# A change to a kernel

A Trainium2 kernel in raw Bass for eight cores. Each change is traced through the code before it is run; then its result is given, and at the end why.

## The inputs

From the reference program:

~~~python
D_MODEL = 1024
BATCH = 16
SEQ = 2048
DEPTH = 2
A_HEADS = 8
A_NOPE = 64
A_ROPE = 32
A_V = 64
A_Q_LORA = 256
A_KV_LORA = 128
ROPE_THETA = 10000.0
Q_BLOCK = 128
B_HEADS = 8
B_HEAD_DIM = 64
B_GROUPS = ((128, 1), (512, 4), (2048, 16))
C_HEADS = 8
C_KV_HEADS = 2
C_HEAD_DIM = 64
C_RADIUS = 128
N_BUCKETS = 32
MAX_DISTANCE = 1024
D_FF_DENSE = 2816
N_EXPERTS = 8
TOP_K = 2
D_FF_EXPERT = 3584
N_BRANCH = 3
EPS = 1e-6
NEG_INF = -1e30
A_COLS = A_Q_LORA + A_KV_LORA + A_ROPE
B_COLS = 3 * B_HEADS * B_HEAD_DIM
C_COLS = (C_HEADS + 2 * C_KV_HEADS) * C_HEAD_DIM
G_COLS = N_BRANCH * D_MODEL
IN_COLS = A_COLS + B_COLS + C_COLS + G_COLS
kernel_name = 'hybrid_gated_mla_dilated_swa_moe_encoder'
def setup_inputs(seed: int = 0) -> dict:
    key = jax.random.key(seed)
    ks = iter(jax.random.split(key, 32))
    n_dense = (DEPTH + 1) // 2
    n_moe = DEPTH // 2
    L = DEPTH
    def nrm(shape, scale):
        return jax.random.normal(next(ks), shape, jnp.float32) * scale
    def gain(shape):
        return 1.0 + nrm(shape, 0.05)
    return {
        'x': nrm((BATCH, SEQ, D_MODEL), 1.0),
        'norm1_g': gain((L, D_MODEL)),
        'w_in': nrm((L, D_MODEL, IN_COLS), D_MODEL ** -0.5),
        'q_norm_g': gain((L, A_Q_LORA)),
        'w_uq': nrm((L, A_Q_LORA, A_HEADS * (A_NOPE + A_ROPE)), A_Q_LORA ** -0.5),
        'kv_norm_g': gain((L, A_KV_LORA)),
        'w_ukv': nrm((L, A_KV_LORA, A_HEADS * (A_NOPE + A_V)), A_KV_LORA ** -0.5),
        'sink_logit': nrm((L, C_HEADS), 0.5),
        'rel_bias': nrm((N_BUCKETS, B_HEADS + C_HEADS), 0.5),
        'w_branch_a': nrm((L, A_HEADS * A_V, D_MODEL), (A_HEADS * A_V) ** -0.5),
        'w_branch_b': nrm((L, B_HEADS * B_HEAD_DIM, D_MODEL), (B_HEADS * B_HEAD_DIM) ** -0.5),
        'w_branch_c': nrm((L, C_HEADS * C_HEAD_DIM, D_MODEL), (C_HEADS * C_HEAD_DIM) ** -0.5),
        'w_out': nrm((L, D_MODEL, D_MODEL), D_MODEL ** -0.5),
        'norm2_g': gain((L, D_MODEL)),
        'ffn_w_gate': nrm((n_dense, D_MODEL, D_FF_DENSE), D_MODEL ** -0.5),
        'ffn_w_up': nrm((n_dense, D_MODEL, D_FF_DENSE), D_MODEL ** -0.5),
        'ffn_w_down': nrm((n_dense, D_FF_DENSE, D_MODEL), D_FF_DENSE ** -0.5),
        'router_w': nrm((n_moe, D_MODEL, N_EXPERTS), D_MODEL ** -0.5),
        'exp_w_gate': nrm((n_moe, N_EXPERTS, D_MODEL, D_FF_EXPERT), D_MODEL ** -0.5),
        'exp_w_up': nrm((n_moe, N_EXPERTS, D_MODEL, D_FF_EXPERT), D_MODEL ** -0.5),
        'exp_w_down': nrm((n_moe, N_EXPERTS, D_FF_EXPERT, D_MODEL), D_FF_EXPERT ** -0.5),
        'final_g': gain((D_MODEL,)),
    }
~~~

## The kernel

This version passes the check below. Parts that the changes do not touch are left out, as marked.

~~~python
import math
from contextlib import ExitStack
import numpy as np
import concourse.bass as bass
import concourse.mybir as mybir
from concourse.bass_utils import run_bass_kernel_spmd
F32 = mybir.dt.float32
BF16 = mybir.dt.bfloat16
I32 = mybir.dt.int32
AF = mybir.ActivationFunctionType
ALU = mybir.AluOpType
AX = mybir.AxisListType
S = 2048
D = 1024
KC = 8
NT = 4
TW = 512
# ... lines 18 to 20 left out
C0 = 1952
# ... lines 22 to 26 left out
GW = 2048
# ... lines 28 to 33 left out
NG = DFE // 512
# ... lines 35 to 45 left out
def _interval(ap):
# ... lines 47 to 50 left out
    lo = hi = ap.offset % ap.ap[0][0]
# ... lines 52 to 61 left out
class Prog:
# ... lines 63 to 78 left out
    def _new_sem(self, name):
        s = self.stack.enter_context(self.nc.semaphore(name))
        self.sems.append(s)
# ... lines 82 to 84 left out
        for (sp, lo, hi) in ivs:
# ... lines 86 to 137 left out
    def retire(self, groups):
        self.gen += 1
        for k in [k for k in self.state if k[0] in groups]:
            st = self.state.pop(k)
            for t in list(st[1]) + ([st[0]] if st[0] is not None else []):
                for (sp, lo, hi) in t[4]:
                    d = self.dead.setdefault(sp, {})
                    o = d.get((lo, hi, t[0]))
                    if o is None or o[1] < t[1]:
                        d[(lo, hi, t[0])] = t
    def op(self, eng, fn, reads=(), writes=(), aps=()):
        ivs = frozenset(v for v in map(_interval, aps) if v is not None)
        waits = self._deps(eng, reads, writes, ivs)
# ... lines 151 to 156 left out
        self.ops[eng].append((fn, waits, self.eng_sem[eng], 1))
        self._update(tok, reads, writes)
    def dma(self, eng, fn, slot, reads=(), writes=(), aps=()):
        ivs = frozenset(v for v in map(_interval, aps) if v is not None)
        waits = self._deps(eng, reads, writes, ivs)
        slot.count += 16
        tok = (slot.sem, slot.count, eng, True, ivs)
        self.ops[eng].append((fn, waits, slot.sem, 16))
        self._update(tok, reads, writes)
    def wait_all(self, eng, keys):
        waits = self._deps(eng, keys, ())
        self.ops[eng].append((None, waits, None, 0))
    def load_flags(self, aps, key):
        for eng in ENGS:
            waits = self._deps(eng, [key], ())
            for b, ap in aps:
                self.ops[eng].append((ap, waits, "flag", b))
# ... lines 174 to 222 left out
def _const_tables():
# ... lines 224 to 235 left out
    mult = np.zeros((16, 4, 512), np.float32)
# ... lines 237 to 240 left out
    mult = mult.reshape(16, GW)
    ident = np.eye(128, dtype=np.float32)
    return rope, oh, mult, ident
def build(nseq=NSEQ, dbg=None, stop=99, do_tables=True, xp=0, flags=()):
    nc = bass.Bass("TRN2", target_bir_lowering=False)
    def din(name, shape, dt=F32):
        return nc.dram_tensor(name, list(shape), dt, kind="ExternalInput").ap()
# ... lines 248 to 275 left out
    ebf_d = [nc.dram_tensor("ebf%d" % i, [NE * NG * 128, 4096], BF16, kind="Internal").ap() for i in range(3)]
# ... lines 277 to 280 left out
    gtab_d = nc.dram_tensor("gtab", [16, GW], BF16, kind="Internal").ap()
    tabb_d = nc.dram_tensor("tabb", [128, 8 * 640], BF16, kind="Internal").ap()
    tabc_d = nc.dram_tensor("tabc", [128, 8 * 384], BF16, kind="Internal").ap()
# ... lines 284 to 287 left out
    with ExitStack() as st:
        P = Prog(nc, st)
        def sb(name, shape, dt):
            return st.enter_context(nc.sbuf_tensor(name, list(shape), dt))
        xT = sb("xT", [128, KC, S], F32)
        hT = sb("hT", [128, KC, S], BF16)
        arena = sb("arena", [128, 49152], BF16)
        wx = sb("wx", [128, 7168], BF16)
# ... lines 296 to 303 left out
        psall = st.enter_context(nc.psum_tensor("ps", [128, 4096], F32))
        ps = [psall[:, i * 512:(i + 1) * 512] for i in range(8)]
        def cv(off, n, dt=BF16):
            if dt == BF16:
                return arena[:, off:off + n]
            return arena[:, off:off + 2 * n].bitcast(F32)
        slots = {}
        def slot(name):
            if name not in slots:
                slots[name] = Slot(P, name)
            return slots[name]
        PSK = [("PS", i) for i in range(8)]
        def mm(out, lhsT, rhs, start, stop, reads, writes):
            P.op("pe", lambda e: e.matmul(out, lhsT=lhsT, rhs=rhs, start=start, stop=stop), reads, writes, (lhsT, rhs))
        def tr(out, in_, reads, writes):
            P.op("pe", lambda e: e.transpose(out, in_, ident[:]), reads, writes, (in_,))
        def act(out, in_, func, reads, writes, scale=None, bias=None, accum=None):
            kw = {}
            if accum is not None:
                kw["accum_out"] = accum
            if scale is not None:
                kw["scale"] = scale
            if bias is not None:
                kw["bias"] = bias
            P.op("act", lambda e: e.activation(out=out, in_=in_, func=func, **kw), reads, writes, (out, in_) + ((accum,) if accum is not None else ()))
        def cp(eng, out, in_, reads, writes):
            if eng == "act":
                P.op("act", lambda e: e.activation(out=out, in_=in_, func=AF.Copy), reads, writes, (out, in_))
            else:
                P.op(eng, lambda e: e.tensor_copy(out=out, in_=in_), reads, writes, (out, in_))
        def tt(out, in0, in1, op, reads, writes, eng="dve"):
            P.op(eng, lambda e: e.tensor_tensor(out=out, in0=in0, in1=in1, op=op), reads, writes, (out, in0, in1))
# ... lines 336 to 348 left out
        def memset(eng, ap, val, writes):
            P.op(eng, lambda e: e.memset(ap, val), (), writes, (ap,))
        def dma(eng, out, in_, sl, reads, writes):
            P.dma(eng, lambda e: e.dma_start(out=out, in_=in_), sl, reads, writes, (out, in_))
# ... lines 353 to 361 left out
        def precast(n):
            for _ in range(n):
                if precast_todo:
                    w, r = precast_todo.pop(0)
                    src = exp_src[w][r * 128:(r + 1) * 128, :].rearrange("p (a c) -> (p a) c", c=2048)
                    dst = ebf_d[w][r * 128:(r + 1) * 128, :].rearrange("p (a c) -> (p a) c", c=2048)
# ... lines 368 to 381 left out
        U = 24576
# ... lines 383 to 387 left out
        R = U + 15872
# ... lines 389 to 426 left out
        def tables_load(h):
            for g, (w, off, back, at) in enumerate(TBG):
                row = (h + 8 * (g == 3)) * GW + g * 512 + 256
                src = bass.AP(gtab_d.tensor, row - back, [[1, 128], [1, w]])
                dma("sp", wx[:, at:at + w], src, slot("tbw%d" % g), [("D", "gtab", j) for j in range(4)], [("T", "tbw", g)])
        def tables_head(h):
            tbb = wx[:, 4640:5280]
            tbc = wx[:, 5280:5664]
            for g, (w, off, back, at) in enumerate(TBG):
                view = wx[:, at:at + w][:, w - 1::-1]
                out = tbc if g == 3 else tbb[:, off:off + w]
                if g == 0:
                    view = view.rearrange("p (a r) -> p r a", r=4)
                    out = out.rearrange("p (r a) -> p r a", r=4)
                cp("pool", out, view, [("T", "tbw", g)], [("T", "tb", g)])
            dma("sp", tabb_d[:, h * 640:(h + 1) * 640], tbb, slot("tabb"), [("T", "tb", g) for g in range(3)], [("D", "tabb", h)])
            dma("sp", tabc_d[:, h * 384:(h + 1) * 384], tbc, slot("tabc"), [("T", "tb", 3)], [("D", "tabc", h)])
        def attention(Q, K, V, scale, h, qkeys, kkeys, vkey, ychunk0, fillers=()):
# ... lines 445 to 448 left out
            fillers = list(fillers)
            nfill = len(fillers)
            steps = [(qt, k2) for qt in range(NT) for k2 in range(8)]
            queue = []
            done = 0
            def pv_one():
                b, k2, qt = queue.pop(0)
                ob = 4 + qt % 2
                for k in range(2):
                    mm(ps[ob][:, :], V[:, 2 * k2 + k, :], Pt[b][:, k * 512:(k + 1) * 512], k2 + k == 0, k2 == 7 and k == 1,
                       [("A", "Pt", b), vkey], [PSK[ob]])
                if k2 == 7:
                    qsl = slice(qt * TW, (qt + 1) * TW)
                    recip(rd[nr, :], ps[ob][dr, :], [PSK[ob]], [("W", "rd")])
                    tt(yT[nr, chunk, qsl], ps[ob][nr, :], rd[nr, :], ALU.mult, [PSK[ob], ("W", "rd")],
                       [("Y", chunk, qt, parity)] + YX)
            for si, (qt, k2) in enumerate(steps):
                b = si % 3
                s0 = 2 * (si % 2)
                for k in range(2):
                    kb = 2 * k2 + k
# ... lines 470 to 472 left out
                if si % 8 == 4 and h < 7:
                    P.wait_all("pool", [("A", "Pt", b)])
                    precast(1)
                queue.append((b, k2, qt))
                if len(queue) > 2:
                    pv_one()
                if done < nfill and done * len(steps) < (si + 1) * nfill:
                    fillers[done]()
                    done += 1
            while queue:
                pv_one()
        def early_a(l, part=None):
            rope = arena[:, 8192:12288].bitcast(F32)
            Wq = cv(R, 2048).rearrange("p (k h c) -> p k h c", k=2, h=8)
            Wkv = cv(R + 2048, 1024)
            Wa = cv(R + 3072, 3072).rearrange("p (k c) -> p k c", k=8)
            Wkpe = cv(R + 6144, 1024).rearrange("p (k c) -> p k c", k=8)
            Wvb = arena[:, 0:4096].rearrange("p (k c) -> p k c", k=8)
            win = w_in_d[l].rearrange("(k p) c -> p k c", p=128)
            if part != 1:
                dma("pool", Wa, win[:, :, 0:384], slot("Wa"), [], [("B", "Wa")])
                dma("pool", Wkpe[:, :, 0:96], win[:, :, 320:416], slot("Wkpe"), [], [("B", "Wkpe", 0)])
                dma("pool", Wkpe[:, :, 96:112], win[:, :, 400:416], slot("Wkpe"), [], [("B", "Wkpe", 1)])
                dma("pool", Wkpe[:, :, 112:128], win[:, :, 384:400], slot("Wkpe"), [], [("B", "Wkpe", 2)])
            if part != 0:
                dma("sp", rope, c_rope_d, slot("rope"), [], [("Y", "rope")])
                dma("pool", Wvb, win[:, :, B0 + 1024:B0 + 1536], slot("Wvb"), [], [("Y", "Wvb")])
                wuq = w_uq_d[l].rearrange("(k p) (h c) -> p k h c", p=128, h=8)
                for kc in range(2):
                    dma("pool", Wq[:, kc, :, 0:96], wuq[:, kc, :, :], slot("Wq%d" % kc), [], [("B", "Wq", 3 * kc + 0)])
# ... lines 503 to 509 stand in the diff
            sqA = arena[:, 18432:19968].rearrange("p (c t) -> p c t", c=3)
            sdA = arena[:, 19968:22016].bitcast(F32).rearrange("p (c t) -> p c t", c=2)
            kt1 = arena[:, 22016:23040].bitcast(F32)
            kt2 = arena[:, 23040:24064].bitcast(F32)
            Wq = cv(R, 2048).rearrange("p (k h c) -> p k h c", k=2, h=8)
            Wkv = cv(R + 2048, 1024)
            Wa = cv(R + 3072, 3072).rearrange("p (k c) -> p k c", k=8)
            Wkpe = cv(R + 6144, 1024).rearrange("p (k c) -> p k c", k=8)
            Wvb = arena[:, 0:4096].rearrange("p (k c) -> p k c", k=8)
            vst = [arena[:, 4096 + i * 768:4864 + i * 768] for i in range(2)]
            memset("pool", Vb[0][:, :, 64:128], 1.0, [("A", "V", 0)])
            memset("pool", Vb[1][:, :, 0:64], 1.0, [("A", "V", 1)])
            for i in range(2):
                memset("pool", vst[i].rearrange("p (q c) -> p q c", q=4)[:, :, 64:128], 1.0, [("Y", "vst1", i)])
            for t in range(NT):
                tsl = slice(t * TW, (t + 1) * TW)
                hk = [("H", kc, t) for kc in range(KC)]
                for c in range(3):
                    for kc in range(KC):
                        mm(ps[c][:, :], Wa[:, kc, c * 128:(c + 1) * 128], hT[:, kc, tsl], kc == 0, kc == KC - 1,
                           [("B", "Wa"), hk[kc]], [PSK[c]])
                for kc in range(KC):
                    mm(ps[3][:, :], Wkpe[:, kc, :], hT[:, kc, tsl], kc == 0, kc == KC - 1, [("B", "Wkpe", 0), ("B", "Wkpe", 1), ("B", "Wkpe", 2), hk[kc]], [PSK[3]])
                for c in range(3):
                    act(sqA[:, c, :], ps[c][:, :], AF.Square, [PSK[c]], [("Y", "sqA", c)])
# ... lines 535 to 561 left out
            def proj_chunks(h):
                hb = h % 2
                voff = 64 if hb else 0
                chunks = []
                def mk_t(t):
                    def f():
                        tsl = slice(t * TW, (t + 1) * TW)
                        for kc in range(2):
                            mm(ps[6][:, :], Wq[:, kc, h, :], qnT[:, kc, tsl], kc == 0, kc == 1,
                               [("B", "Wq", x) for x in range(3 * kc, 3 * kc + 3)] + [("Y", "qnT", kc, t)], [PSK[6]])
                        tt(Qb[hb][:, tsl], ps[6][:, :], rope[:, tsl], ALU.mult, [PSK[6], ("Y", "rope")], [("A", "Q", hb, t)])
                        mm(ps[7][0:64, :], Wkv[:, h * 128:h * 128 + 64], kvnT[:, tsl], True, True,
                           [("B", "Wkv"), ("Y", "kvnT", t)], [PSK[7]])
                        cp(EVAC, Kb[hb][0:64, tsl], ps[7][0:64, :], [PSK[7]], [("A", "K", hb, t)])
                    return f
                def mk_v(half):
                    def f():
                        bank = 6 + half
                        pv = ps[bank][:, :].rearrange("p (b c) -> p b c", b=8)
                        for j in range(8):
                            tb = half * 8 + j
                            mm(pv[:, j, :], kvnT[:, tb * 128:(tb + 1) * 128], Wkv[:, h * 128 + 64:h * 128 + 128], True, True,
                               [("B", "Wkv"), ("Y", "kvnT", tb // 4)], [PSK[bank]])
                        cp(EVAC, Vb[hb][:, half * 8:half * 8 + 8, voff:voff + 64], pv, [PSK[bank]], [("A", "V", hb)])
                    return f
                for t in range(NT):
                    chunks.append(mk_t(t))
                for half in range(2):
                    chunks.append(mk_v(half))
                return chunks
            for c in proj_chunks(0):
                c()
            if first:
# ... lines 595 to 608 stand in the diff
            tabs = [cv(20736 + i * 1280, 1280).rearrange("p (h c) -> p h c", h=2) for i in range(2)]
# ... lines 610 to 618 stand in the diff
                for w in range(2):
# ... lines 620 to 650 stand in the diff
                        units.append(mk(w, t))
                return units
# ... lines 653 to 661 stand in the diff
                    pv = []
# ... lines 663 to 669 stand in the diff
                        qk = []
                        pv = []
                        for k in range(2):
                            j = 2 * j2 + k
                            lo = max(0, 128 * j - 64)
                            hi = min(512, 128 * j + 192)
# ... lines 676 to 682 stand in the diff
                    pv = []
                    for k in range(2):
                        kb = 2 * k2 + k
                        a0 = 32 * kb - 16
                        lo = max(0, a0)
                        hi = min(512, a0 + 64)
                        qv = bass.AP(Q.tensor, Q[rows, 64 + a0:64 + a0 + 1].offset, [list(Q[rows, 0:1].ap[0]), [512, 4], [1, 64]])
# ... lines 690 to 696 stand in the diff
                nr = slice(64 * (h % 2), 64 * (h % 2) + 64)
                dr = slice(64 - 64 * (h % 2), 128 - 64 * (h % 2))
                chunk = 4 + h // 2
                for r in range(4):
                    rd_ = rdb[r % 2]
                    act(rd_[nr, :], ps[r][dr, :], AF.Ln, [PSK[r]], [("W", "rdb", r % 2)])
                    act(rd_[nr, :], rd_[nr, :], AF.Exp, [("W", "rdb", r % 2)], [("W", "rdb", r % 2)], scale=-1.0)
                    tt(yT[nr, chunk, r::4], ps[r][nr, :], rd_[nr, :], ALU.mult, [PSK[r], ("W", "rdb", r % 2)],
                       [("Y", chunk, r, h % 2)])
            queue = []
            def pv_one():
                h, b, pv, last = queue.pop(0)
                i = (h // 2) % 2
                for n_, (o, v, r, oc, pc, first) in enumerate(pv):
                    mm(ps[r][:, oc], v, Pb[b][:, pc], first, last and n_ >= len(pv) - 4,
# ... lines 712 to 723 stand in the diff
                    units = proj_units(h // 2 + 1)
                steps = head_steps(h)
# ... lines 726 to 732 stand in the diff
                    n += 1
                    for (oc, kk, qq) in qk:
                        mm(ps[sbk][:, oc], kk, qq, True, True, qkk, [PSK[sbk]])
                    act(Pb[b], ps[sbk][:, :], AF.Exp, [PSK[sbk]], [("A", "Pb", b)], scale=0.125)
                    pvw = Pb[b].rearrange("p (n c) -> p n c", n=nb)
                    tt(pvw, pvw, tab, ALU.mult, [("A", "Pb", b), ("Y", "tabs", i)], [("A", "Pb", b)])
                    queue.append((h, b, pv, si == len(steps) - 1))
# ... lines 740 to 766 stand in the diff
                    dma("pool", Wq[q % 2][:, :, w * 64:(w + 1) * 64], win[:, :, c0:c0 + 64], slot("Wcq%d_%d" % (q % 2, w)), [], [("A", "Wcq", q % 2, w)])
            def proj_q(q):
                i = q % 2
                def mk(t):
                    def f():
                        for kc in range(KC):
                            mm(ps[7][:, :], Wq[i][:, kc, :], hT[:, kc, t * TW:(t + 1) * TW], kc == 0, kc == KC - 1,
                               [("A", "Wcq", i, 0), ("A", "Wcq", i, 1), ("H", kc, t)], [PSK[7]])
                        cp("dve", Qc[i][:, 128 + t * TW:128 + (t + 1) * TW], ps[7][:, :], [PSK[7]], [("A", "Q", i, t)])
                    return f
# ... lines 777 to 787 stand in the diff
                        mm(ps[bank][:, j * 128:(j + 1) * 128], hT[:, kc, tb * 128:(tb + 1) * 128], Wkv[:, kc, 128:256], kc == 0, kc == KC - 1,
# ... lines 789 to 800 stand in the diff
                di = slice(64 - 64 * (h // 4), 128 - 64 * (h // 4))
                chunk = 8 + h // 2
                col = l * 8 + h
                rd_ = rdc[n % 2]
                rk = ("A", "rdc", n % 2)
                act(rd_[ni, :], ps[bank][di, :], AF.Ln, [PSK[bank], ("C", "esink")], [rk], bias=esink[di, col:col + 1])
                act(rd_[ni, :], rd_[ni, :], AF.Exp, [rk], [rk], scale=-1.0)
                tt(yT[nr, chunk, t * TW:(t + 1) * TW], ps[bank][ni, :], rd_[ni, :], ALU.mult, [PSK[bank], rk], [("Y", chunk, t, h % 2)])
            queue = []
            fin = [0]
            def pv_one():
                hi_, h, w, b, k2 = queue.pop(0)
                for k in range(2):
                    kb = 2 * k2 + k
                    segs = []
                    for qb in range(max(0, kb - 1), min(16, kb + 2)):
                        if segs and segs[-1][0] // 4 == qb // 4 and (qb <= kb or kb == 0):
                            segs[-1][1] = qb + 1
                        else:
                            segs.append([qb, qb + 1])
                    for (s0, s1) in segs:
                        st_ = kb == 0 or (kb % 4 == 3 and s0 == kb + 1)
                        bank = (hi_ * 4 + s0 // 4) % 3
                        c0 = (s0 % 4) * 128
                        p0 = k * 384 + (s0 - kb + 1) * 128
                        n_ = (s1 - s0) * 128
                        mm(ps[bank][:, c0:c0 + n_], Vc[:, kb, w * 64:w * 64 + 128], Pc[b][:, p0:p0 + n_], st_, kb == 15 or (kb % 4 == 0 and kb > 0 and s1 == kb),
                           [("A", "Pc", b), ("A", "V", kb // 4), ("A", "ones")], [PSK[bank]])
                    if kb % 4 == 0 and kb > 0 or kb == 15:
# ... lines 830 to 866 stand in the diff
            Wg = [wx[:, i * 2048:(i + 1) * 2048].rearrange("p (k c) -> p k c", k=8) for i in range(2)]
            Wbr = [wx[:, 4096 + i * 1024:4096 + (i + 1) * 1024].rearrange("p (k c) -> p k c", k=4) for i in range(2)]
            gsb = [wx[:, 6144 + i * 512:6144 + (i + 1) * 512] for i in range(2)]
            win = w_in_d[l].rearrange("(k p) c -> p k c", p=128)
            n = 0
            m = 0
            for cp in range(4):
                for b in range(3):
                    wi = n % 2
                    n += 1
                    col = G0 + b * 1024 + cp * 256
                    dma("pool", Wg[wi], win[:, :, col:col + 256], slot("Wg%d" % wi), [], [("W", "Wg", wi)])
                    wbr = w_br_d[b][l].rearrange("(k p) c -> p k c", p=128)
                    dma("pool", Wbr[wi], wbr[:, :, cp * 256:(cp + 1) * 256], slot("Wbr%d" % wi), [], [("W", "Wbr", wi)])
                    precast(1)
                    for cc in range(2):
                        c = 2 * cp + cc
                        csl = slice(cc * 128, (cc + 1) * 128)
                        for t in range(NT):
                            tsl = slice(t * TW, (t + 1) * TW)
# ... lines 887 to 889 left out
                            pb = ps[2 + gb]
                            for kc in range(KC):
                                mm(pg[:, :], Wg[wi][:, kc, csl], hT[:, kc, tsl], kc == 0, kc == KC - 1,
                                   [("W", "Wg", wi), ("H", kc, t)], [PSK[gb]])
# ... lines 894 to 1061 left out
        def park(s, t, stage):
# ... lines 1063 to 1091 left out
            if stage == 0:
                for j in range(4):
# ... lines 1094 to 1097 left out
                    for half in range(2):
                        bank = (2 * tb + half) % 4
                        pv = ps[bank][:, :].rearrange("p (k c) -> p k c", k=4)
# ... lines 1101 to 1158 left out
        def moe_blocks():
# ... lines 1160 to 1165 left out
            hb = hT[:].rearrange("p k s -> p (k s)")
# ... lines 1167 to 1178 left out
            B = 45056
# ... lines 1180 to 1223 left out
            def load_w(c):
                T, w = divmod(c, 2)
# ... lines 1226 to 1249 left out
            def transp(b):
                hi = b % 2
                for kc2 in range(4):
                    bank = 4 + kc2
                    pv = ps[bank][:, :].bitcast(BF16).rearrange("p (k c) -> p k c", k=2)
# ... lines 1255 to 1272 left out
            for b in range(NBLK):
                hi = b % 2
# ... lines 1275 to 1277 left out
                for g in range(NG):
                    T = b * NG + g
# ... lines 1280 to 1305 left out
                for tb in range(4):
# ... lines 1307 to 1319 left out
                    act(fss[xi], fss[xi], AF.Sqrt, [("M", "fss", xi), ("C", "cst")], [("M", "fss", xi)], scale=1.0 / D, bias=cst[:, 0:1])
                    recip(fss[xi], fss[xi], [("M", "fss", xi)], [("M", "fss", xi)])
                    stt(xrow[xi], osb[oi], fss[xi], gbc, ALU.mult, ALU.mult, ok + [("M", "fss", xi), ("M", "gbc")], [("M", "xrow", xi)])
# ... lines 1323 to 1326 left out
                if b >= NMIN - 1:
                    P.wait_all("sp", [("D", w, b, tb) for w in ("out", "xr") for tb in range(4)] + [("M", "WR", i) for i in range(7)]
                               + [("M", "hg", j) for j in range(4)] + [("M", "ent", i) for i in range(3)])
        def chain(gcol, base):
            waiting = []
            def post(t):
                if waiting:
                    norm_b(waiting.pop(), gcol, base, 2 + (t + 1) % 2)
                norm_a(t, gcol, base)
                waiting.append(t)
                if t == NT - 1:
                    norm_b(waiting.pop(), gcol, base, 2 + t % 2)
            return post
        for t in range(NT):
            load_xT(0, t, ("sp", "act"))
        early_a(0)
        first_norm = chain(0, TOP if False else 33792)
        for t in range(NT):
            first_norm(t)
# ... lines 1346 to 1359 stand in the diff
                    P.emit()
                    return nc
                gate_phase(l)
                if l == 0:
                    late = [out_norm(l, l * 16 + 8)]
                    P.retire(("G", "W", "Y"))
                    ffn_groups(ffn_wg_d[0], ffn_wu_d[0], ffn_wd_d[0], DFF, [0], late, chain(16, 33792))
                    fence()
                else:
                    out_park(l, s)
                    fence()
        moe_blocks()
        P.emit()
    return nc
class KeyList(tuple):
    pass
def _flat(keys):
    out = []
    for k in keys:
        if isinstance(k, KeyList):
            out.extend(k)
        else:
            out.append(k)
    return out
def _host_consts(inp):
    rope, oh, mult, ident = _const_tables()
# ... lines 1386 to 1435 left out
~~~

## The check

Each version is built for the chip and then run in the instruction-level simulator with its race detector on. The run must end, and the outputs must be finite and agree with the reference within bounds. A version can fail by a data race, a semaphore race, a deadlock, NaN or inf, wrong values, a read of memory that it has not written, or a refusal by the build. The simulator fills memory that was never written with NaN and refuses most reads of bytes that still belong to an earlier tile.

## Change 1, to the kernel above

~~~diff
--- before.py
+++ after.py
@@ -503,7 +503,7 @@
                     dma("pool", Wq[:, kc, :, 96:112], wuq[:, kc, :, 80:96], slot("Wq%d" % kc), [], [("B", "Wq", 3 * kc + 1)])
                     dma("pool", Wq[:, kc, :, 112:128], wuq[:, kc, :, 64:80], slot("Wq%d" % kc), [], [("B", "Wq", 3 * kc + 2)])
                 dma("pool", Wkv, w_ukv_d[l], slot("Wkv"), [], [("B", "Wkv")])
-        def mixer_a(l, first):
+        def mixer_a(l, first, ahead):
             rope = arena[:, 8192:12288].bitcast(F32)
             qnT = arena[:, 12288:16384].rearrange("p (c s) -> p c s", c=2)
             kvnT = arena[:, 16384:18432]
@@ -595,14 +595,17 @@
                 tables_first()
             for h in range(8):
                 hb = h % 2
+                extra = []
+                if h == 7:
+                    P.retire(("Y", "B", "T", "W"))
+                    extra = ahead()
                 if first:
                     tables_load(h)
                 attention(Qb[hb], Kb[hb], Vb[hb], 96.0 ** -0.5, h,
                           [("A", "Q", hb, t) for t in range(NT)],
                           [KeyList([("A", "K", hb, t), ("A", "Kpe", hb, t, 0), ("A", "Kpe", hb, t, 1)]) for t in range(NT)],
-                          ("A", "V", hb), 0, fillers=(proj_chunks(h + 1) if h + 1 < 8 else []) + ([lambda h=h: tables_head(h)] if first else []))
+                          ("A", "V", hb), 0, fillers=(proj_chunks(h + 1) if h + 1 < 8 else extra) + ([lambda h=h: tables_head(h)] if first else []))
         def mixer_b(l):
-            Vp = [cv(U + i * 9216, 9216).rearrange("p (o b c) -> p o b c", o=3, b=16) for i in range(2)]
             Kp = [cv(U + 18432 + i * 2048, 2048) for i in range(2)]
             Pb = [cv(U + 22528 + i * 512, 512) for i in range(4)]
             Qp = [cv(16384 + i * 2176, 2176) for i in range(2)]
@@ -610,9 +613,6 @@
             Wqk = [wx[:, i * 5120:i * 5120 + 2048].rearrange("p (k c) -> p k c", k=8) for i in range(2)]
             rdb = [wx[:, 2048 + i * 1024:3072 + i * 1024].bitcast(F32) for i in range(2)]
             win = w_in_d[l].rearrange("(k p) c -> p k c", p=128)
-            for i in range(2):
-                memset("pool", Qp[i][:, 0:64], 0.0, [("A", "Qz", i)])
-                memset("pool", Qp[i][:, 2112:2176], 0.0, [("A", "Qz", i)])
             vbk = [("D", "vb", tb) for tb in range(16)]
             def load_pair(pp):
                 i = pp % 2
@@ -620,31 +620,35 @@
                     c0 = B0 + w * 512 + pp * 128
                     dma("pool", Wqk[i][:, :, w * 128:(w + 1) * 128], win[:, :, c0:c0 + 128], slot("Wqk%d_%d" % (i, w)), [], [("W", "Wqk", i, w)])
                 dma("sp", tabs[i].rearrange("p h c -> p (h c)"), tabb_d[:, pp * 1280:(pp + 1) * 1280], slot("tabl%d" % i), [("D", "tabb", 2 * pp), ("D", "tabb", 2 * pp + 1)], [("Y", "tabs", i)])
-            def load_v(pp):
+            def vpos(pp, o, blk):
+                if pp == 0 and o > 0:
+                    return 7168 + o * 3072 + blk * 192
+                return U + (pp % 2) * 9216 + o * 3072 + blk * 192
+            def load_v(pp, os_):
                 i = pp % 2
-                for r in range(4):
-                    for o in range(3):
+                for o in os_:
+                    for r in range(4):
                         if o == 0:
                             src = bass.AP(vb_d.tensor, r * 512 * 768 + pp * 192, [[768, 128], [128 * 768, 4], [1, 192]])
                         elif o == 1:
                             src = bass.AP(vb_d.tensor, r * 768 + pp * 192, [[4 * 768, 128], [512 * 768, 4], [1, 192]])
                         else:
                             src = bass.AP(vb_d.tensor, r * 768 + pp * 192, [[16 * 768, 128], [4 * 768, 4], [1, 192]])
-                        dma("sp", Vp[i][:, o, r * 4:r * 4 + 4, :], src, slot("Vp%d_%d_%d" % (i, o, r)), vbk, [("A", "Vp", i, o, r)])
-            def proj_units(pp):
+                        dma("sp", cv(vpos(pp, o, 4 * r), 768).rearrange("p (b c) -> p b c", b=4), src, slot("Vp%d_%d_%d" % (i, o, r)), vbk, [("A", "Vp", i, o, r)])
+            def proj_units(pp, pb=(7, 7)):
                 i = pp % 2
                 units = []
                 def mk(w, t):
                     def f():
                         tsl = slice(t * TW, (t + 1) * TW)
                         for kc in range(KC):
-                            mm(ps[7][:, :], Wqk[i][:, kc, w * 128:(w + 1) * 128], hT[:, kc, tsl], kc == 0, kc == KC - 1,
-                               [("W", "Wqk", i, w), ("H", kc, t)], [PSK[7]])
+                            mm(ps[pb[w]][:, :], Wqk[i][:, kc, w * 128:(w + 1) * 128], hT[:, kc, tsl], kc == 0, kc == KC - 1,
+                               [("W", "Wqk", i, w), ("H", kc, t)], [PSK[pb[w]]])
                         if w == 0:
                             dst = Qp[i][:, 64:2112].rearrange("p (r a) -> p r a", r=4)[:, :, t * 128:(t + 1) * 128]
-                            cp("dve", dst, ps[7].rearrange("p (a r) -> p r a", r=4), [PSK[7]], [("A", "Q", i, t)])
+                            cp("dve", dst, ps[pb[w]].rearrange("p (a r) -> p r a", r=4), [PSK[pb[w]]], [("A", "bQ", i, t)])
                         else:
-                            cp("dve", Kp[i][:, tsl], ps[7], [PSK[7]], [("A", "K", i, t)])
+                            cp("dve", Kp[i][:, tsl], ps[pb[w]], [PSK[pb[w]]], [("A", "bK", i, t)])
                     return f
                 for t in range(NT):
                     for w in range(2):
@@ -653,9 +657,11 @@
             def head_steps(h):
                 i = (h // 2) % 2
                 rows = slice(64 * (h % 2), 64 * (h % 2) + 64)
-                vc = slice(64 * (h % 2), 64 * (h % 2) + 128)
+                def V(o, blk):
+                    at = vpos(h // 2, o, blk) + 64 * (h % 2)
+                    return arena[:, at:at + 128]
                 tab = tabs[i][:, h % 2, :]
-                Q, K, V = Qp[i], Kp[i], Vp[i]
+                Q, K = Qp[i], Kp[i]
                 steps = []
                 for r in range(4):
                     qk = []
@@ -663,7 +669,7 @@
                     for m in range(4):
                         c0 = r * 512 + m
                         qk.append((slice(m * 128, m * 128 + 128), K[rows, r + 4 * m:r + 4 * m + 2033:16], Q[rows, 64 + c0:64 + c0 + 509:4]))
-                        pv.append((2, V[:, 2, r * 4 + m, vc], r, slice(m, m + 509, 4), slice(m * 128, m * 128 + 128), m == 0))
+                        pv.append((2, V(2, r * 4 + m), r, slice(m, m + 509, 4), slice(m * 128, m * 128 + 128), m == 0))
                     steps.append((qk, tab[:, 512:640].unsqueeze(1).broadcast_to([128, 4, 128]), 4, pv))
                 for r in range(4):
                     for j2 in range(2):
@@ -676,7 +682,7 @@
                             p0 = k * 256 - (128 * j - 64)
                             q0 = 64 + r * 512 + 128 * j - 64
                             qk.append((slice(k * 256, k * 256 + 256), K[rows, 512 * j + r:512 * j + r + 509:4], Q[rows, q0:q0 + 256]))
-                            pv.append((1, V[:, 1, r * 4 + j, vc], r, slice(lo, hi), slice(p0 + lo, p0 + hi), False))
+                            pv.append((1, V(1, r * 4 + j), r, slice(lo, hi), slice(p0 + lo, p0 + hi), False))
                         steps.append((qk, tab[:, 256:512].unsqueeze(1).broadcast_to([128, 2, 256]), 2, pv))
                 for k2 in range(8):
                     qk = []
@@ -690,7 +696,7 @@
                         qk.append((slice(k * 256, k * 256 + 256), K[rows, kb * 128:(kb + 1) * 128], qv))
                         for r in range(4):
                             p0 = k * 256 + r * 64 - a0
-                            pv.append((0, V[:, 0, kb, vc], r, slice(lo, hi), slice(p0 + lo, p0 + hi), False))
+                            pv.append((0, V(0, kb), r, slice(lo, hi), slice(p0 + lo, p0 + hi), False))
                     steps.append((qk, tab[:, 0:256].unsqueeze(1).broadcast_to([128, 2, 256]), 2, pv))
                 return steps
             def finalize(h):
@@ -712,12 +718,22 @@
                        [("A", "Pb", b)] + [("A", "Vp", i, o, x) for x in range(4)], [PSK[r]])
                 if last:
                     finalize(h)
-            load_pair(0)
-            load_v(0)
-            for f in proj_units(0):
-                f()
-            n = 0
-            for h in range(8):
+            def pre():
+                load_pair(0)
+                for i in range(2):
+                    memset("pool", Qp[i][:, 0:64], 0.0, [("A", "bQz", i, 0)])
+                    memset("pool", Qp[i][:, 2112:2176], 0.0, [("A", "bQz", i, 1)])
+                load_v(0, (2, 1))
+                return proj_units(0, (6, 7))
+            def main(ahead):
+                load_v(0, (0,))
+                n = 0
+                units = []
+                for h in range(8):
+                    n, units = head(h, n, units, ahead)
+                while queue:
+                    pv_one()
+            def head(h, n, units, ahead):
                 i = (h // 2) % 2
                 if h % 2 == 0 and h < 6:
                     load_pair(h // 2 + 1)
@@ -726,7 +742,7 @@
                 mine = units[:4] if h % 2 == 0 else units[4:]
                 if h >= 6:
                     mine = []
-                qkk = [("A", "Q", i, t) for t in range(NT)] + [("A", "K", i, t) for t in range(NT)] + [("A", "Qz", i)]
+                qkk = [("A", "bQ", i, t) for t in range(NT)] + [("A", "bK", i, t) for t in range(NT)] + [("A", "bQz", i, z) for z in range(2)]
                 for si, (qk, tab, nb, pv) in enumerate(steps):
                     b = n % 4
                     sbk = 4 + n % 3
@@ -740,27 +756,27 @@
                     if len(queue) > 3:
                         pv_one()
                     if si == 4 and h % 2 == 0 and h < 6:
-                        load_v(h // 2 + 1)
+                        load_v(h // 2 + 1, (2, 1, 0))
+                    if h == 6 and si == 4:
+                        P.retire(("A", "Y", "W"))
+                        units = ahead()
+                    if h >= 6 and units and si in (7, 9, 11, 13, 15, 17, 19) + ((1, 3, 5) if h == 7 else ()):
+                        units.pop(0)()
                     if mine and si in (2, 4, 9, 14):
                         mine.pop(0)()
-            while queue:
-                pv_one()
+                return n, units
+            return pre, main
         def mixer_c(l):
             Vc = cv(U, 3072).rearrange("p (b c) -> p b c", b=16)
             Kc = cv(U + 3072, 2048)
-            Qc = [cv(U + 5120 + i * 2304, 2304) for i in range(2)]
+            Qc = [cv(U + 5120 + i * 15360, 2304) for i in range(2)]
             Pc = [cv(U + 9728 + i * 768, 768) for i in range(4)]
-            tabs = cv(U + 12800, 3072).rearrange("p (h c) -> p h c", h=8)
+            heads = [q + 4 * w for q in range(4) for w in range(2)]
+            tabs = {h: cv(U + (7424 if n < 4 else 12800) + (n % 4) * 384, 384) for n, h in enumerate(heads)}
             rdc = [cv(U + 15872 + i * 1024, 512, F32) for i in range(2)]
-            Wkv = cv(U + 17920, 2048).rearrange("p (k c) -> p k c", k=8)
-            Wq = [cv(U + 19968 + i * 1024, 1024).rearrange("p (k c) -> p k c", k=8) for i in range(2)]
+            Wkv = cv(U + 18432, 2048).rearrange("p (k c) -> p k c", k=8)
+            Wq = [wx[:, i * 1024:(i + 1) * 1024].rearrange("p (k c) -> p k c", k=8) for i in range(2)]
             win = w_in_d[l].rearrange("(k p) c -> p k c", p=128)
-            memset("pool", Vc[:, :, 64:128], 1.0, [("A", "ones")])
-            for i in range(2):
-                memset("pool", Qc[i][:, 0:128], 0.0, [("A", "Qz", i)])
-                memset("pool", Qc[i][:, 2176:2304], 0.0, [("A", "Qz", i)])
-            dma("act", cv(U + 12800, 3072), tabc_d, slot("tabl"), [("D", "tabc", h) for h in range(8)], [("A", "tabs")])
-            dma("pool", Wkv, win[:, :, C0 + 512:C0 + 768], slot("Wkvc"), [], [("A", "Wkvc")])
             def load_q(q):
                 for w in range(2):
                     c0 = C0 + (q + 4 * w) * 64
@@ -777,11 +793,11 @@
                 return [mk(t) for t in range(NT)]
             def mk_k(t):
                 for kc in range(KC):
-                    mm(ps[6][:, :], Wkv[:, kc, 0:128], hT[:, kc, t * TW:(t + 1) * TW], kc == 0, kc == KC - 1,
-                       [("A", "Wkvc"), ("H", kc, t)], [PSK[6]])
-                cp("act", Kc[:, t * TW:(t + 1) * TW], ps[6][:, :], [PSK[6]], [("A", "K", t)])
+                    mm(ps[7][:, :], Wkv[:, kc, 0:128], hT[:, kc, t * TW:(t + 1) * TW], kc == 0, kc == KC - 1,
+                       [("A", "Wkvc"), ("H", kc, t)], [PSK[7]])
+                cp("act", Kc[:, t * TW:(t + 1) * TW], ps[7][:, :], [PSK[7]], [("A", "K", t)])
             def mk_v(b4):
-                bank = 4 + b4 % 2
+                bank = 7
                 for j in range(4):
                     tb = 4 * b4 + j
                     for kc in range(KC):
@@ -789,12 +805,24 @@
                            [("A", "Wkvc"), ("H", kc, b4)], [PSK[bank]])
                 cp("act", Vc[:, b4 * 4:b4 * 4 + 4, :].rearrange("p b (x c) -> p b x c", x=3)[:, :, 0::2, :],
                    ps[bank].rearrange("p (b w c) -> p b w c", b=4, w=2), [PSK[bank]], [("A", "V", b4)])
-            load_q(0)
-            q0 = proj_q(0)
-            for t in range(NT):
-                mk_k(t)
-                q0[t]()
-                mk_v(t)
+            def load_tabs(ns):
+                for n in ns:
+                    h = heads[n]
+                    dma("sp", tabs[h], tabc_d[:, h * 384:(h + 1) * 384], slot("tabc%d" % n), [("D", "tabc", h)], [("A", "tabs", h)])
+            def pads(i):
+                memset("pool", Qc[i][:, 0:128], 0.0, [("A", "cQz", i, 0)])
+                memset("pool", Qc[i][:, 2176:2304], 0.0, [("A", "cQz", i, 1)])
+            def pre():
+                dma("pool", Wkv, win[:, :, C0 + 512:C0 + 768], slot("Wkvc"), [], [("A", "Wkvc")])
+                load_q(0)
+                load_tabs(range(4))
+                memset("pool", Vc[:, :, 64:128], 1.0, [("A", "ones")])
+                pads(0)
+                q0 = proj_q(0)
+                units = []
+                for t in range(NT):
+                    units += [lambda t=t: mk_k(t), q0[t], lambda t=t: mk_v(t)]
+                return units
             def finalize(h, t, bank, n):
                 nr = slice(64 * (h % 2), 64 * (h % 2) + 64)
                 ni = slice(64 * (h // 4), 64 * (h // 4) + 64)
@@ -830,37 +858,41 @@
                         t = (kb - 1) // 4
                         finalize(h, t, (hi_ * 4 + t) % 3, fin[0])
                         fin[0] += 1
-            n = 0
-            hi_ = 0
-            for q in range(4):
-                i = q % 2
-                units = []
-                if q < 3:
-                    load_q(q + 1)
-                    units = proj_q(q + 1)
-                for w in range(2):
-                    h = q + 4 * w
-                    rows = slice(64 * w, 64 * w + 64)
-                    for k2 in range(8):
-                        b = n % 4
-                        sbk = 3 + 2 * (n % 2)
-                        n += 1
-                        for k in range(2):
-                            kb = 2 * k2 + k
-                            mm(ps[sbk + k][:, 0:384], Kc[rows, kb * 128:(kb + 1) * 128], Qc[i][rows, kb * 128:kb * 128 + 384], True, True,
-                               [("A", "K", kb // 4), ("A", "Qz", i)] + [("A", "Q", i, t) for t in range(NT)], [PSK[sbk + k]])
-                        sv = psall[:, sbk * 512:(sbk + 2) * 512].rearrange("p (k c) -> p k c", k=2)[:, :, 0:384]
-                        pvw = Pc[b].rearrange("p (k c) -> p k c", k=2)
-                        act(pvw, sv, AF.Exp, [PSK[sbk], PSK[sbk + 1]], [("A", "Pc", b)], scale=0.125)
-                        tt(pvw, pvw, tabs[:, h, :].unsqueeze(1).broadcast_to([128, 2, 384]), ALU.mult, [("A", "Pc", b), ("A", "tabs")], [("A", "Pc", b)])
-                        queue.append((hi_, h, w, b, k2))
-                        if len(queue) > 2:
-                            pv_one()
-                        if k2 in (3, 7) and units:
-                            units.pop(0)()
-                    hi_ += 1
-            while queue:
-                pv_one()
+            def main():
+                load_tabs(range(4, 8))
+                pads(1)
+                n = 0
+                hi_ = 0
+                for q in range(4):
+                    i = q % 2
+                    units = []
+                    if q < 3:
+                        load_q(q + 1)
+                        units = proj_q(q + 1)
+                    for w in range(2):
+                        h = q + 4 * w
+                        rows = slice(64 * w, 64 * w + 64)
+                        for k2 in range(8):
+                            b = n % 4
+                            sbk = 3 + 2 * (n % 2)
+                            n += 1
+                            for k in range(2):
+                                kb = 2 * k2 + k
+                                mm(ps[sbk + k][:, 0:384], Kc[rows, kb * 128:(kb + 1) * 128], Qc[i][rows, kb * 128:kb * 128 + 384], True, True,
+                                   [("A", "K", kb // 4), ("A", "cQz", i, 0), ("A", "cQz", i, 1)] + [("A", "Q", i, t) for t in range(NT)], [PSK[sbk + k]])
+                            sv = psall[:, sbk * 512:(sbk + 2) * 512].rearrange("p (k c) -> p k c", k=2)[:, :, 0:384]
+                            pvw = Pc[b].rearrange("p (k c) -> p k c", k=2)
+                            act(pvw, sv, AF.Exp, [PSK[sbk], PSK[sbk + 1]], [("A", "Pc", b)], scale=0.125)
+                            tt(pvw, pvw, tabs[h].unsqueeze(1).broadcast_to([128, 2, 384]), ALU.mult, [("A", "Pc", b), ("A", "tabs", h)], [("A", "Pc", b)])
+                            queue.append((hi_, h, w, b, k2))
+                            if len(queue) > 2:
+                                pv_one()
+                            if k2 in (3, 7) and units:
+                                units.pop(0)()
+                        hi_ += 1
+                while queue:
+                    pv_one()
+            return pre, main
         def gate_phase(l):
             merged = cv(U, 16384).rearrange("p (c s) -> p c s", c=8)
             mtemp = cv(U + 16384, 4096, F32).rearrange("p (c s) -> p c s", c=2)
@@ -1346,14 +1378,17 @@
         fence()
         for s in range(nseq):
             for l in range(NL):
-                mixer_a(l, s == 0 and l == 0)
+                b_pre, b_main = mixer_b(l)
+                c_pre, c_main = mixer_c(l)
+                mixer_a(l, s == 0 and l == 0, b_pre)
                 fence()
                 P.retire(("W", "T"))
-                mixer_b(l)
+                b_main(c_pre)
                 fence()
                 P.retire(("W",))
-                mixer_c(l)
+                c_main()
                 fence()
+                P.retire(("W",))
                 if dbg == ("y", s, l):
                     dma("sp", dbg_d, arena[:, 0:24576], slot("dbg"), [("Y", "dump")], [("D", "dbg")])
                     P.wait_all("sp", [("D", "dbg")])
~~~

### Trace

1. Hunks in order.
 - `mixer_a` gains `ahead`. At h=7 it retires groups Y, B, T, W, calls `ahead()`, and passes the result as fillers (banks 6, 7).
 - `mixer_b` drops `Vp` for `vpos`. Pair 0's o=1,2 blocks go to arena 10240..16384.
 - `load_v` takes a list of o. `proj_units` takes banks. Keys become `bQ`, `bK`, `bQz`.
 - `head_steps` reads V through `V(o, blk)`.
 - B's prologue becomes `pre`, its loop `main` and `head`. At h=6, si=4, it retires A, Y, W and calls C's `pre`.
 - `mixer_c` moves Qc[1], tabs, Wkv and Wq (to wx), puts mk_k and mk_v on bank 7, and splits into `pre` and `main`.
 - The driver builds the closures first and adds a retire of W after C.

2. How is an access ordered when two names share bytes? `op` calls `_deps(eng, reads, writes, ivs)`. `retire` moves each token, reader or writer, with its intervals `t[4]` into `self.dead`, and `_deps` walks `for (sp, lo, hi) in ivs`. Live states are matched by key, retired ones by interval. The body of `_deps` is left out, but this is the printed design. The danger is therefore two live keys on the same bytes, or an operand absent from `aps`. `mm` passes lhsT and rhs, `act` out and in, `tt` all three, `dma` both. PSUM goes by PSK, group "PS", which no printed retire names.

3. What is still live in A when B's `pre` is emitted at h=7? Fillers of h=6 are all emitted: with nfill at most 7, `done * 32 < (si + 1) * nfill` releases every one within 32 steps. Rope (8192..12288), qnT (12288..16384), kvnT (16384..18432), sqA and sdA (18432..22016) are therefore finished and retired.
 `pre` writes: Wqk[0] at wx 0..2048; tabs[0] at 20736..22016; Qp[0] 16384..18560 and Qp[1]'s pads up to 20736; Vp o=1 at 7168+3072=10240..13312, o=2 at 13312..16384; Kp[0] at U+18432=43008..45056.
 Head 7 of A writes yT chunk 3, 6144..8192, so no overlap there. Kp[0] lies past R=40448, on Wkv and Wa of group B, retired. A's live Q, K, V, Pt buffers sit on left-out lines. In the old kernel Wq and Wkv at R coexisted with them throughout A, so bytes R to R+3072 are clear of them; the rest of Kp[0], on Wa, likely is too.

4. Do wx users in A's head 7 collide with Wqk[0]? `tables_load(7)` comes after `ahead()`, with live T keys. Out widths are 640 and 384 in all, with tbb at 4640 and tbc at 5280..5664. The `at` offsets of TBG and the place of `rd` are left out. No printed line puts them below 2048, so this stays an unseen point, not a finding.

5. PSUM in A's head 7: scores use banks 0..3 (s0 is 0 or 2), PV uses 4 and 5, B's units use `pb=(6, 7)`. Proj_chunks used 6 and 7 earlier under the same PSK keys, so WAR holds. After A, `proj_units(pp)` uses the default (7, 7) and scores in B use `4 + n % 3`, 4..6. No two roles share a bank.

6. Pair 0's V lies where B will store yT: chunk 5 is 10240..12288, chunk 6 up to 14336, chunk 7 up to 16384, under unrelated keys. Heads 0 and 1 write chunk 4 only, 8192..10240. `finalize(2)` writes chunk 5 on DVE after reading `PSK[r]` and rdb, which need head 2's PV matmuls. Those follow every PV of heads 0 and 1 in the PE stream, and the Trainium skill's tensor engine page states that MATMULs start and complete in program order. The wait therefore covers the old reads. Chunks 6 and 7 come later still.

7. V reloads: pp=1 goes to U+9216..18432 at h=0, si=4, after the fence. pp=2 goes to U..U+9216 at h=2, si=4, with keys `("A","Vp",0,o,r)`. At that point the queue holds only steps 2, 3, 4 of head 2, so all pair 0 reads are recorded. The slot's next 16 is issued only after the PE reads that waited for the first 16, so no increment of one load can fill another's wait.

8. Units across heads: at h=6 `units` is still the 8-entry list of pair 3, since `mine` is a slice copy. Would stale units run? The pop needs si in 7, 9, ..., and si=4 replaces the list first. C's list has 12. Head 6 has si 7..19 odd, 7 pops; head 7 has 10 slots. All 12 run. The return value carries the rest across.

9. C's `pre` during heads 6 and 7. Live B data is pair 3, i=1: Kp[1] U+20480..22528, Qp[1] 18560..20736, tabs[1] 22016..23296, Vp[1] U+9216..18432, Pb U+22528..24576, rdb wx 2048..4096.
 C writes Vc U..3072, Kc ..5120, Qc[0] ..7424, four tables 7424..8960, Wkv U+18432..20480 (Kp[0]), Wcq wx 0..1024. All fall on the i=0 side: pair 2's V and K, whose last readers are head 5. Head 5's queue entries have drained by si=4, and Wqk[0] was last read in head 3.
 Reads of pair 3 after the mid-head retire find their writers in `dead` through lhsT, rhs, in0 and in1.

10. C's main: Qc[1] U+20480..22784, Pc U+9728..12800, tables 12800..14336, rdc 15872..17920. These overlay Kp[1], Pb[0] and Vp[1], and come after `fence()`. The body of `fence` is left out, but the old mixer_c wrote these same A regions across that fence. Table index: heads = 0,4,1,5,2,6,3,7; main's order q, w gives the same sequence, and h=2 is n=4, loaded by `load_tabs(range(4, 8))`. Source columns h*384 match tables_head. Each dict entry is [128,384], and `unsqueeze(1)` gives the same shape as before.

11. First-read checks: `bQz` both halves are in qkk; `cQz` i=0 is set in pre, i=1 by `pads(1)`, before q=1. The ones column and mk_v write disjoint columns of Vc, and both are read by key or interval. mk_v on bank 7 uses four sequential groups at distinct columns; `start` clears bits, not data, and each group ends before the next. Operand kinds are unchanged: pool memsets and DMAs touch SBUF only. The table DMA on SP is a plain copy.

12. Deadlock: every wait names an instruction emitted earlier, and every engine runs its list in order, so moving work earlier cannot close a cycle. New semaphores: tabc0..7 replace `tabl`, seven more. The total is on unseen lines, and the Trainium skill's limit of 256 cannot be checked here.

13. Weighing: no certain fault found. The riskiest new access is pair 0's V at 10240..16384 beneath later yT chunks, closed by `[PSK[r], ("W", "rdb", r % 2)]` in `finalize` together with PE order. The remaining risk is the unseen wx placement of `rd` and TBG against Wqk[0], which would show as a data race. The forecast is a pass.

Verdict before the run: it passes the check (chance of passing: 80 in 100).

### Result

The version passed the check. It also gave the right result on a Trainium2 chip.

## Why change 1 passed

A near version failed with a semaphore race:

~~~text
SemaphoreRace: DVE (I-62758) waits for semaphore $156 s_tabl1 >= 32, which can be met by SP (I-79527) (incremented it to 32) and also by SP (I-79560) (incremented it to 48): on hardware the wait may pass after either.
~~~

From that version to this one:

~~~diff
--- before.py
+++ after.py
@@ -722,6 +722,6 @@
                 load_pair(0)
                 for i in range(2):
-                    memset("pool", Qp[i][:, 0:64], 0.0, [("A", "bQz", i)])
-                    memset("pool", Qp[i][:, 2112:2176], 0.0, [("A", "bQz", i)])
+                    memset("pool", Qp[i][:, 0:64], 0.0, [("A", "bQz", i, 0)])
+                    memset("pool", Qp[i][:, 2112:2176], 0.0, [("A", "bQz", i, 1)])
                 load_v(0, (2, 1))
                 return proj_units(0, (6, 7))
@@ -743,5 +743,5 @@
                 if h >= 6:
                     mine = []
-                qkk = [("A", "bQ", i, t) for t in range(NT)] + [("A", "bK", i, t) for t in range(NT)] + [("A", "bQz", i)]
+                qkk = [("A", "bQ", i, t) for t in range(NT)] + [("A", "bK", i, t) for t in range(NT)] + [("A", "bQz", i, z) for z in range(2)]
                 for si, (qk, tab, nb, pv) in enumerate(steps):
                     b = n % 4
@@ -809,8 +809,8 @@
                 for n in ns:
                     h = heads[n]
-                    dma("sp", tabs[h], tabc_d[:, h * 384:(h + 1) * 384], slot("tabl%d" % n), [("D", "tabc", h)], [("A", "tabs", h)])
+                    dma("sp", tabs[h], tabc_d[:, h * 384:(h + 1) * 384], slot("tabc%d" % n), [("D", "tabc", h)], [("A", "tabs", h)])
             def pads(i):
-                memset("pool", Qc[i][:, 0:128], 0.0, [("A", "cQz", i)])
-                memset("pool", Qc[i][:, 2176:2304], 0.0, [("A", "cQz", i)])
+                memset("pool", Qc[i][:, 0:128], 0.0, [("A", "cQz", i, 0)])
+                memset("pool", Qc[i][:, 2176:2304], 0.0, [("A", "cQz", i, 1)])
             def pre():
                 dma("pool", Wkv, win[:, :, C0 + 512:C0 + 768], slot("Wkvc"), [], [("A", "Wkvc")])
@@ -880,5 +880,5 @@
                                 kb = 2 * k2 + k
                                 mm(ps[sbk + k][:, 0:384], Kc[rows, kb * 128:(kb + 1) * 128], Qc[i][rows, kb * 128:kb * 128 + 384], True, True,
-                                   [("A", "K", kb // 4), ("A", "cQz", i)] + [("A", "Q", i, t) for t in range(NT)], [PSK[sbk + k]])
+                                   [("A", "K", kb // 4), ("A", "cQz", i, 0), ("A", "cQz", i, 1)] + [("A", "Q", i, t) for t in range(NT)], [PSK[sbk + k]])
                             sv = psall[:, sbk * 512:(sbk + 2) * 512].rearrange("p (k c) -> p k c", k=2)[:, :, 0:384]
                             pvw = Pc[b].rearrange("p (k c) -> p k c", k=2)
~~~

The easiest break is a semaphore shared between B's tables and C's prefetched ones. `pre` of C now runs inside head 6 of B. B's `load_pair` counts on `slot("tabl%d" % i)`; C's `load_tabs` counts on `slot("tabc%d" % n)`, so no count is shared.

The near version wrote `slot("tabl%d" % n)` there. Recounted, `tabl1` reaches 16 with pair 1, 32 with pair 3 and 48 with C's n=1 (head 4), which matches the message. The DVE wait for 32 is likely head 6's first table multiply. C's load lands on pair 2's old V bytes, so it waits for head 5's readers, but nothing makes it wait for that DVE wait or for pair 3's table load, whose increment that wait counts. `tabl0` escapes: its wait for 32 precedes head 5's PV matmuls, which C's load waits for.

The rule is in the message and the Trainium skill's page on DMA bandwidth and descriptors: with two DMAs in flight on one semaphore, one DMA's early engine completions can fill the other's count. The diff also gives each pad memset its own key; the message names only `s_tabl1` and does not concern those keys. A chip run of the near version: not run. In the kernel before the change, C used the separate name `tabl`, after `fence()`.

The other close place, pair 0's V under later yT chunks, is held by finalize reading `PSK[r]` behind in-order PE matmuls.

The trace in hindsight. Steps 6, 7 and 9 decided it and recount correctly. Step 7 tests slot reuse for V only; step 12 names tabc0..7 merely to count semaphores and never asks whether a table slot is shared with B, which is what the near version broke.

Step 10 is false in "the old mixer_c wrote these same A regions": the old layout ended at U+22016 (`U + 19968` plus 2048), while Qc[1] now reaches U+22784, so 768 columns are new there.

Steps 2, 3, 4, 10 and 12 rest on left-out lines: `_deps`, the places of A's Q, K, V and Pt buffers, the offsets of TBG and `rd`, `fence`, and the semaphore total. The passing check settles the doubts of steps 4 and 12 for this version.

To carry over. When a phase's loads are moved ahead into the phase before, compare its slot names with those still counted there: where the earlier wait does not count the later increment, a shared semaphore needs that increment ordered after that wait or after the increments it counts; otherwise the later load needs a name of its own.
